# A change to a kernel

A Trainium2 kernel in Tile for eight cores. Each change is traced through the code before it is run; then its result is given, and at the end why.

## The inputs

From the reference program:

~~~python
D_MODEL = 1024
BATCH = 1
SEQ = 256
DEPTH = 1
SSM_GROUP = 16
N_SSM_GROUPS = 32
SSM_WIDTH = SSM_GROUP * N_SSM_GROUPS
SSM_STATE = 64
DT_MIN = 0.001
DT_MAX = 0.1
N_HEADS = 8
HEAD_DIM = 64
ATTN_WIDTH = N_HEADS * HEAD_DIM
MOBA_BLOCK = 256
MOBA_TOPK = 3
Q_CHUNK = 128
ROPE_THETA = 10000.0
D_FF = 2816
RMS_EPS = 1e-6
NEG_INF = -1e30
IN_WIDTH = SSM_WIDTH + 3 * ATTN_WIDTH + 2 * D_MODEL
kernel_name = "hybrid_s5_moba_macaron_block"
_drawn_inputs = setup_float32
def setup_float32(seed: int = 0) -> dict:
    key = jax.random.key(0)
    ks = iter(jax.random.split(key, 40))
    def nrm(shape, scale):
        return jax.random.normal(next(ks), shape, jnp.float32) * scale
    def gain(shape):
        return 1.0 + nrm(shape, 0.01)
    G, P, Hg = N_SSM_GROUPS, SSM_STATE, SSM_GROUP
    a_im_base = jnp.pi * jnp.arange(P, dtype=jnp.float32)
    return {
        "x": nrm((BATCH, SEQ, D_MODEL), 1.0),
        "ffn1_norm": gain((DEPTH, D_MODEL)),
        "ffn1_w_gate": nrm((DEPTH, D_MODEL, D_FF), D_MODEL ** -0.5),
        "ffn1_w_up": nrm((DEPTH, D_MODEL, D_FF), D_MODEL ** -0.5),
        "ffn1_w_down": nrm((DEPTH, D_FF, D_MODEL), D_FF ** -0.5),
        "mix_norm": gain((DEPTH, D_MODEL)),
        "w_in": nrm((DEPTH, D_MODEL, IN_WIDTH), D_MODEL ** -0.5),
        "ssm_a_re": -0.5 + nrm((DEPTH, G, P), 0.01),
        "ssm_a_im": a_im_base + nrm((DEPTH, G, P), 0.01),
        "ssm_b_re": nrm((DEPTH, G, P, Hg), (2.0 * Hg) ** -0.5),
        "ssm_b_im": nrm((DEPTH, G, P, Hg), (2.0 * Hg) ** -0.5),
        "ssm_c_re": nrm((DEPTH, G, Hg, P), (2.0 * P) ** -0.5),
        "ssm_c_im": nrm((DEPTH, G, Hg, P), (2.0 * P) ** -0.5),
        "ssm_d": nrm((DEPTH, SSM_WIDTH), 1.0),
        "ssm_log_dt": jax.random.uniform(next(ks), (DEPTH, G), jnp.float32, math.log(DT_MIN), math.log(DT_MAX)),
        "glu_w": nrm((DEPTH, SSM_WIDTH, SSM_WIDTH), SSM_WIDTH ** -0.5),
        "glu_b": nrm((DEPTH, SSM_WIDTH), 0.01),
        "w_branch_ssm": nrm((DEPTH, SSM_WIDTH, D_MODEL), SSM_WIDTH ** -0.5),
        "w_branch_attn": nrm((DEPTH, ATTN_WIDTH, D_MODEL), ATTN_WIDTH ** -0.5),
        "w_out": nrm((DEPTH, D_MODEL, D_MODEL), D_MODEL ** -0.5),
        "ffn2_norm": gain((DEPTH, D_MODEL)),
        "ffn2_w_gate": nrm((DEPTH, D_MODEL, D_FF), D_MODEL ** -0.5),
        "ffn2_w_up": nrm((DEPTH, D_MODEL, D_FF), D_MODEL ** -0.5),
        "ffn2_w_down": nrm((DEPTH, D_FF, D_MODEL), D_FF ** -0.5),
        "final_norm": gain((D_MODEL,)),
    }
def setup_float32(seed=0):
    import zlib
    import numpy as np
    out = dict(_drawn_inputs(seed))
    spreads = {}
    factors = {'ffn1_norm': 8.0,
     'mix_norm': 8.0,
     'ssm_a_re': 64.0,
     'ssm_a_im': 41.36,
     'ssm_b_re': 60.816,
     'ssm_b_im': 59.384,
     'ssm_c_re': 59.76,
     'ssm_c_im': 59.6,
     'ssm_log_dt': 43.208,
     'glu_b': 200.0,
     'ffn2_norm': 199.436,
     'final_norm': 184.773}
    for name, (base, spread) in spreads.items():
        noise = np.random.default_rng([zlib.crc32(name.encode()), seed]).standard_normal(out[name].shape)
        drawn = base * np.exp(spread * noise) if base else spread * noise
        out[name] = __import__('jax').numpy.asarray(drawn.astype(out[name].dtype))
    for name, factor in factors.items():
        out[name] = (out[name] * factor).astype(out[name].dtype)
    return out
def setup_inputs():
    return {k: jnp.asarray(v).astype(jnp.bfloat16) for k, v in setup_float32(0).items()}
~~~

## The kernel

This version passes the check below. Parts that the changes do not touch are left out, as marked.

~~~python
import math
import ml_dtypes
import numpy as np
import concourse.bass as bass
import concourse.tile as tile
from concourse import mybir
_N_CORES = 8
ALL = ("core_a", "core_b", "hbm")
BF = mybir.dt.bfloat16
F32 = mybir.dt.float32
AF = mybir.ActivationFunctionType
OP = mybir.AluOpType
AX = mybir.AxisListType
D = 1024
T = 256
KT = 8
FF = 352
NJ = 22
TC = 4
NB = T // TC
# ... lines 21 to 23 left out
TWO_PI = 6.2831849
# ... lines 25 to 48 left out
def _rope_tables():
# ... lines 50 to 52 left out
    ang = (inv[:, None] * pos[None, :]).astype(np.float32)
# ... lines 54 to 60 left out
def kernel(tc, ins, outs):
    nc = tc.nc
    out = outs[0]
    V, S, G, PE, SP = nc.vector, nc.scalar, nc.gpsimd, nc.tensor, nc.sync
    groups = [list(range(8))]
    NK = TC + 1
    with (
        tc.sbuf_pool(name="c", bufs=1) as sb,
        tc.psum_pool(name="ps", bufs=1) as pp,
        tc.manual_schedule(),
    ):
# ... lines 72 to 78 stand in the diff
            if op1 is None:
                return (e or V).tensor_scalar(out=o, in0=a, scalar1=s1, scalar2=None, op0=op0)
            return (e or V).tensor_scalar(out=o, in0=a, scalar1=s1, scalar2=s2, op0=op0, op1=op1)
        def mm(o, l, r, st, sp):
            return PE.matmul(o, lhsT=l, rhs=r, start=st, stop=sp)
        def after(dma, inst):
            tc.add_manual_dep(dma.ins, inst.ins.name, mybir.DependencyInfo(mybir.DependencyClass.Sync, mybir.DependencyReason.DATA), reason="load order")
        ones = sbt([128, 256], BF, "ones")
# ... lines 87 to 94 stand in the diff
        scr = sbt([128, 16], F32, "scr")
        a_in = sbt([128, 2, 2], BF, "a_in")
        b_in = sbt([128, 2, 2, 16], BF, "b_in")
        c_in = sbt([64, 2, 2, 64], BF, "c_in")
        ldt = sbt([128, 2], BF, "ldt")
        d_in = sbt([64, 1], BF, "d_in")
        glub = sbt([128, 4], BF, "glub")
        g1 = sbt([128, KT], BF, "g1")
        gains = sbt([128, 2], BF, "gains")
        fgb = sbt([128, 128], BF, "fgb")
        x_sb = sbt([128, 2, D], BF, "x_sb")
        xo_sb = sbt([128, 2, 128], BF, "xo_sb")
        wg = [sbt([128, KT, FF], BF, f"wg{i}") for i in range(2)]
        wu = [sbt([128, KT, FF], BF, f"wu{i}") for i in range(2)]
        wd = [sbt([128, 11, 256], BF, f"wd{i}") for i in range(2)]
        win = sbt([128, KT, 4, 64], BF, "win")
# ... lines 111 to 113 left out
        wba = sbt([128, 4, 128], BF, "wba")
        wo = sbt([128, KT, 128], BF, "wo")
        rope = sbt([128, 2, T], BF, "rope")
        rope_d = nc.inline_tensor(_rope_tables(), name="rope_tab")
        Z = sbt([128, 2, TC, 2, 4, 16], BF, "Z")
# ... lines 119 to 124 left out
        hall = [sbt([128, 11, 2, T], BF, f"hall{i}") for i in range(2)]
        xg1 = sbt([128, KT, T], BF, "xg1")
        ssa = sbt([8, T], BF, "ssa")
        yall = sbt([128, 4, T], BF, "yall")
        oall = sbt([128, 4, T], BF, "oall")
# ... lines 130 to 137 stand in the diff
            return SP.dma_start(out=(wg if nm == "gate" else wu)[i][:, a:a + n], in_=src[:, a:a + n])
        def load_d(i, Rs=range(8), eng=None):
            vd = ins[f"ffn{i+1}_w_down"][0].rearrange("(R j q e) c -> R q j (e c)", R=8, j=11, q=16)
            return [(eng or SP).dma_start(out=wd[i][16 * R:16 * R + 16], in_=vd[R]) for R in Rs]
        def load_win(s):
            return SP.dma_start(out=win[:, :, s, :], in_=vw[:, :, bass.ds(pid * 64 + 512 * s, 64)])
        def load_wga(s):
            return SP.dma_start(out=wga[:, :, s, :], in_=vw[:, :, bass.ds(pid * 128 + 2048 + 1024 * s, 128)])
        SP.dma_start(out=x_sb[:, 0, :], in_=ins["x"][0, 0:128, :])
        SP.dma_start(out=x_sb[:, 1, :], in_=ins["x"][0, 128:256, :])
        for a, n in ((0, 1), (1, 1), (2, 2), (4, 2), (6, 2)):
            load_w(0, "gate", a, n)
        for a in range(0, KT, 2):
            load_w(0, "up", a, 2)
# ... lines 152 to 161 stand in the diff
        G.memset(onesf[:], 1.0)
        G.affine_select(out=identf[:], in_=onesf[:], pattern=[[1, 128]], compare_op=OP.is_equal, fill=0.0, base=0, channel_multiplier=-1)
        vl = ins["ssm_log_dt"][0].rearrange("(r g) -> g r", g=2)
        for g in range(2):
            (G if g == 0 else S).dma_start(out=ldt[g * 64:(g + 1) * 64, :], in_=vl[g:g + 1, :].broadcast_to([64, 2]))
        for ci_, nm in enumerate(("re", "im")):
            (G if ci_ == 0 else S).dma_start(out=a_in[:, ci_, :], in_=ins["ssm_a_" + nm][0].rearrange("a b -> (a b)").rearrange("(r q) -> q r", r=2))
        G.dma_start(out=g1[:], in_=ins["ffn1_norm"][0].rearrange("(p j) -> p j", j=KT))
        nscr = [0]
        def warm_act(func, dep):
            i = nscr[0]
            nscr[0] += 1
            n = dep.shape[0]
            S.activation(out=scr[0:n, i:i + 1], in_=dep, func=func, scale=0.0, bias=onec[0:n, 0:1])
        def warm_pe(n, cols=256, dep=None):
            pw = bank([128, 256], F32, f"pw{nscr[0]}")
            nscr[0] += 1
            for i in range(n):
                mm(pw[:, 0:cols], ones[:, 0:128], (dep if dep is not None else ones[:])[:, 0:cols], True, True)
# ... lines 181 to 185 left out
        G.affine_select(out=mask[:], in_=mask[:], pattern=[[-1, 128]], compare_op=OP.is_ge, fill=NEG, base=0, channel_multiplier=1)
        for ci_, nm in enumerate(("re", "im")):
            G.dma_start(out=b_in[:, ci_], in_=ins["ssm_b_" + nm][0].rearrange("a b h -> (a b) h").rearrange("(r q) h -> q r h", r=2))
            vc = ins["ssm_c_" + nm][0].rearrange("g h p -> (g h) p")
            G.dma_start(out=c_in[:, ci_], in_=vc.unsqueeze(1).broadcast_to([64, 2, 64]))
        V.memset(Z[:], 0.0)
        V.memset(Gk[:], 0.0)
# ... lines 193 to 201 stand in the diff
                s = sems.pop(0)
                inc = cc.remote_dma_broadcast_einops(dst, src, remote_sem=s, repeat=pattern, sizes=sizes)
                tr = cc.last_trigger
                cc.wait_inc(s, inc, acquire=[dst])
                return tr
            def spread(dst, src, q, j):
                return bcast(dst, src, "R (q j) f -> S (R q) j f", q=q, j=j)
            def rsq(o, i):
                S.activation(out=o, in_=i, func=AF.Abs_reciprocal_sqrt, scale=1.0 / D, bias=epsc[0:o.shape[0], 0:1])
# ... lines 211 to 215 left out
            mk = t("mk", [128, 2, NK])
            ang, ra, ck = t("ang", [128, 2, 2, NK]), t("ra", [128, 2, 2, NK]), t("ck", [128, 2, 2, NK])
            nck = t("nck", [128, 2, NK])
            bang, rb = t("bang", [128, 2, 2, NB]), t("rb", [128, 2, 2, NB])
            EF = t("EF", [128, 2, 2 * NB], BF)
            bb = t("bb", [128, 2, 2, 16])
            t1, t2 = t("t1", [128, 2, 2, 16]), t("t2", [128, 2, 2, 16])
            q1, q2 = t("q1", [128, 2, 2, TC, 16]), t("q2", [128, 2, 2, TC, 16])
# ... lines 224 to 241 left out
            def setup_b():
# ... lines 243 to 247 left out
                tt(th4[:], th4[:], rr[:], OP.subtract, e=G)
                tt(ang[:], ang[:], ra[:], OP.subtract, e=G)
            def setup_b2(n):
                if n == 0:
                    tt(bang[:, 1], kb(NB), b2(th4[:], NB), OP.mult)
                    V.reciprocal(den[:], den[:])
                    ts(bang[:, 0], bang[:, 1], 0.25, OP.add)
# ... lines 255 to 271 stand in the diff
                tt(fi[:], fb[:], den[:], OP.mult)
            def b3(ap2):
                return ap2.unsqueeze(2).broadcast_to([128, 2, 16])
            def bk(ap, n):
                return ap.unsqueeze(2).broadcast_to([128, 2, n, 16])
# ... lines 277 to 279 left out
            def setup_d():
                for c, (p, q, op) in enumerate(PL):
                    tt(t1[:, c], b3(frr[:]), b_in[:, p], OP.mult)
                    tt(t2[:, c], b3(fi[:]), b_in[:, q], OP.mult)
                for c, (p, q, op) in enumerate(PL):
                    tt(bb[:, c], t1[:, c], t2[:, c], op)
# ... lines 286 to 296 stand in the diff
                    PE.transpose(pc[:, c, :], c_in[:, c].rearrange("p a b -> p (a b)"), ident[0:64, 0:64])
                for hf in range(2):
                    sl = slice(hf * 64, hf * 64 + 64)
                    pv_ = pc[:].rearrange("p c (r g h) -> p c r g h", r=2, g=2)
                    S.activation(out=cs[sl], in_=pv_[sl, :, :, hf, :], func=AF.Copy)
            def setup_e():
                g0 = None
                for c in range(2):
                    i = tt(r1[:, c], bk(cs[:, 0], NK), kc(ck[:, 0] if c == 0 else nck[:], NK), OP.mult, e=G)
# ... lines 306 to 313 stand in the diff
            def setup_z(pr):
                pz = bank([64, TC, 2, 128], BF, f"pz{pr}")
                for k in range(TC):
                    for c in range(2):
                        PE.transpose(pz[:, k, c, :], Z[:, pr, k, c].rearrange("p a b -> p (a b)"), ident[:])
                V.tensor_copy(out=ZT[:, pr], in_=pz[:])
            def setup_k():
                pk = bank([64, TC, 64], F32, "pk")
                n = 0
                for pr in range(2):
                    for c in range(2):
                        mm(pk[:], Z[:, pr, 0, c].rearrange("p a b -> p (a b)"), Gk[:, pr, c, 0:TC].rearrange("p k a b -> p k (a b)"), n == 0, False)
                        n += 1
                mm(pk[:, 0], dI[:], ident[0:64, 0:64], False, True)
                S.activation(out=Kt[:], in_=pk[:], func=AF.Copy)
            xT = sbt([128, KT, T], BF, "xT")
            ss0 = sbt([128, 2], F32, "ss0")
            junk = sbt([128, D], BF, "junk")
            junk2 = sbt([128, D], BF, "junk2")
            g1f = sbt([128, KT], F32, "g1f")
# ... lines 334 to 339 stand in the diff
            S.activation(out=dt_[:], in_=ldt[:], func=AF.Exp)
            S.activation(out=junk[:], in_=x_sb[:, 1, :], func=AF.Square, accum_out=ss0[:, 1:2])
            pts = []
            for h in range(2):
                pt = bank([128, KT, 128], BF, f"pt{h}")
                pts.append(pt)
                xv = x_sb[:, h, :].rearrange("p (c j) -> p j c", j=KT)
                for j in range(KT):
                    PE.transpose(pt[:, j, :], xv[:, j, :], ident[:])
            def evac(h, a, n):
                hs = slice(h * 128, (h + 1) * 128)
                tt(xT[:, a:a + n, hs], pts[h][:, a:a + n, :], g1f[:, a:a + n].unsqueeze(2).broadcast_to([128, n, 128]), OP.mult)
            evac(0, 0, 2)
# ... lines 353 to 384 stand in the diff
                    S.activation(out=gs[q][0:m], in_=gf[q][0:m], func=AF.Silu)
# ... lines 386 to 420 stand in the diff
                        if n in hooks:
                            hooks[n]()
                    for q, k0, k1 in uorder:
                        part(wu[i], pu_, q, k0, k1)
                    setup_b2(0)
                    f_g(0)
                    f_g(1)
                    setup_b2(1)
                    f_u(0)
                    f_g(2)
                    f_h(0)
# ... lines 432 to 460 stand in the diff
                o = sbt([128, T], F32, name)
                rsq(o[:], p[:])
# ... lines 463 to 482 stand in the diff
            df = sbt([64, 1], F32, "df")
# ... lines 484 to 506 stand in the diff
            SP.dma_start(out=glw[:], in_=ins["glu_w"][0].rearrange("(p j) c -> p j c", j=4))
# ... lines 508 to 541 stand in the diff
            def bc2(ap):
                return ap.unsqueeze(1).broadcast_to([128, 2, 2 * NB])
            tt(VE[:], pVv, bc2(EF[:, 0]), OP.mult)
            tt(VF[:], pVv, bc2(EF[:, 1]), OP.mult)
            W_ = sbt([128, 2, 2 * NB], F32, "W_")
            tt(W_[:, 0], VE[:, 0], VF[:, 1], OP.add)
            tt(W_[:, 1], VE[:, 1], VF[:, 0], OP.subtract)
# ... lines 549 to 560 stand in the diff
            pqs = bank([128, T], F32, "pqs")
            mm(pqs[:], perm[:], q_sb[:], True, True)
            S.activation(out=qs[:], in_=pqs[:], func=AF.Copy)
            tt(qb[:], qs[:], rn[:, 1], OP.mult, e=G)
# ... lines 565 to 570 left out
            tt(ZE[:], z_[:], bc2(EF[:, 0]), OP.mult)
            tt(ZF[:], z_[:], bc2(EF[:, 1]), OP.mult)
            zr = lambda Z_, c: Z_[:, c].rearrange("p (r j) -> p r j", r=2)[:, :, 0:NB - 1]
            tt(SS[:, 0, :, 1:NB], zr(ZE, 0), zr(ZF, 1), OP.subtract)
# ... lines 575 to 586 stand in the diff
                        mm(py[:, tI, :], Gk[:, pr, c, tI + 1].rearrange("p a b -> p (a b)"), SS[:, c, pr, :], False, tI == TC - 1 and pr == 1 and c == 1)
            y_sb = sbt([64, NB, TC], BF, "y_sb")
            gy = S.activation(out=y_sb[:], in_=py[:].rearrange("p a b -> p b a"), func=AF.Gelu_apprx_tanh)
            try_ = spread(yall[:], y_sb[:].rearrange("p a b -> p (a b)"), 16, 4)
            L = load_w(1, "gate", 0, 4)
            after(L, gy)
# ... lines 593 to 595 left out
            P = sbt([128, 2, T], BF, "P")
            nmx = sbt([128, 2], F32, "nmx")
            sm = sbt([128, 2], F32, "sm")
            pSs = [bank([128, T], F32, f"pS{h}") for h in range(2)]
            mm(pSs[0][:, 0:128], qr[:, 0:128], kr[:, 0:128], True, False)
            mm(pSs[0][:, 0:128], ident[:], mask[:], False, True)
# ... lines 602 to 618 stand in the diff
            def glu_mm(j2):
                pz_ = bank([128, T], F32, f"pzz{j2}")
# ... lines 621 to 683 stand in the diff
                rsq(inv2t[:], p2[:])
# ... lines 685 to 720 stand in the diff
~~~

## The check

Each version is built for the chip and then run in the instruction-level simulator with its race detector on. The run must end, and the outputs must be finite and agree with the reference within bounds. A version can fail by a data race, a semaphore race, a deadlock, NaN or inf, wrong values, a read of memory that it has not written, or a refusal by the build. The simulator fills memory that was never written with NaN and refuses most reads of bytes that still belong to an earlier tile. Tile gives a tile its slot at its first write; tiles of one tag take their slots in the order in which the code first writes them, while other ready work may be reordered; a deadlock over slots is found when the kernel is built.

## Change 1, to the kernel above

~~~diff
--- before.py
+++ after.py
@@ -72,7 +72,9 @@
         def sbt(shape, dt, name):
             return sb.tile(shape, dt, name=name)
         def bank(shape, dt, name):
-            return pp.tile(shape, dt, name=name, tag="bank", bufs=8)
+            return pp.tile(shape, dt, name=name, tag="bank", bufs=6)
+        def accb(shape, dt, name):
+            return pp.tile(shape, dt, name=name, tag="acc", bufs=2)
         def tt(o, a, b, op, e=None):
             return (e or V).tensor_tensor(out=o, in0=a, in1=b, op=op)
         def ts(o, a, s1, op0, s2=None, op1=None, e=None):
@@ -87,8 +89,9 @@
         identf = sbt([128, 128], F32, "identf")
         onesf = sbt([128, 128], F32, "onesf")
         ident = sbt([128, 128], BF, "ident")
+        ident2f = sbt([128, 128], F32, "ident2f")
+        ident4f = sbt([128, 128], F32, "ident4f")
         ident2 = sbt([128, 128], BF, "ident2")
-        ident4 = sbt([128, 128], BF, "ident4")
         mask = sbt([128, 128], BF, "mask")
         epsc = sbt([128, 1], F32, "epsc")
         onec = sbt([128, 1], F32, "onec")
@@ -130,8 +133,9 @@
         mall = sbt([128, KT, T], BF, "mall")
         xg2 = sbt([128, KT, T], BF, "xg2")
         ssb = sbt([8, T], BF, "ssb")
-        xf = sbt([128, KT, T + 2], BF, "xf")
-        shared = [hall[0], hall[1], xg1, ssa, yall, oall, mall, xg2, ssb, xf]
+        xf = [sbt([128, KT, 128], BF, f"xf{h}") for h in range(2)]
+        sf = [sbt([128, KT], F32, f"sf{h}") for h in range(2)]
+        shared = [hall[0], hall[1], xg1, ssa, yall, oall, mall, xg2, ssb, xf[0], xf[1], sf[0], sf[1]]
         vw = ins["w_in"][0].rearrange("(p j) c -> p j c", j=KT)
         def load_w(i, nm, a, n):
             src = ins[f"ffn{i+1}_w_{nm}"][0].rearrange("(p j) c -> p j c", j=KT)
@@ -152,10 +156,8 @@
         pid = SP.partition_id()
         vx = ins["x"][0].rearrange("(h p) d -> p h d", h=2)
         SP.dma_start(out=xo_sb[:], in_=vx[:, :, bass.ds(pid * 128, 128)])
-        load_d(0)
         load_win(0)
-        SP.dma_start(out=gains[:, 0:1], in_=ins["mix_norm"][0].rearrange("(p o) -> p o", o=1))
-        SP.dma_start(out=d_in[:], in_=ins["ssm_d"][0].rearrange("(p o) -> p o", o=1))
+        load_d(0, range(0, 6))
         V.memset(ones[:], 1.0)
         V.memset(epsc[:], EPS)
         V.memset(onec[:], 1.0)
@@ -193,9 +195,10 @@
         V.tensor_copy(out=ident[:], in_=identf[:])
         ts(ident2[:], identf[:], 2.0, OP.mult)
         V.tensor_copy(out=kk[:], in_=kki[:])
-        ts(ident4[:], identf[:], 4.0, OP.mult)
+        G.tensor_scalar(out=ident4f[:], in0=identf[:], scalar1=4.0, scalar2=None, op0=OP.mult)
+        G.tensor_scalar(out=ident2f[:], in0=identf[:], scalar1=2.0, scalar2=None, op0=OP.mult)
         warm_pe(14)
-        NS = 16
+        NS = 23
         with tc.collective(replica_groups=groups, shared_outs=[t[:] for t in shared], sems=NS) as cc:
             sems = list(cc.sems)
             def bcast(dst, src, pattern, **sizes):
@@ -255,17 +258,20 @@
                 else:
                     ts(rb[:], bang[:], MAGIC, OP.add, MAGIC, OP.subtract)
                     tt(bang[:], bang[:], rb[:], OP.subtract)
+            def setup_cb0():
+                S.activation(out=ck[:], in_=ang[:], func=AF.Sin, scale=TWO_PI)
+                S.activation(out=EF[:], in_=bang[:].rearrange("p a b c -> p a (b c)"), func=AF.Sin, scale=TWO_PI)
+                for c in range(2):
+                    tt(ck[:, c], ck[:, c], mk[:], OP.mult)
+                ts(nck[:], ck[:, 1], -1.0, OP.mult)
             def setup_cb():
                 ni = ck[:, 1, :, 1]
-                for c in range(2):
-                    tt(ck[:, c], ck[:, c], mk[:], OP.mult)
                 ts(gm[:, 0:1], gains[:, 0:1], 0.5, OP.mult)
                 ts(nr[:], ck[:, 0, :, 1], 1.0, OP.subtract)
                 tt(tmq[:], ni, ai, OP.mult)
                 tt(fb[:], ni, ar, OP.mult)
                 tt(fa[:], nr[:], ar, OP.mult)
                 tt(tmp[:], nr[:], ai, OP.mult)
-                ts(nck[:], ck[:, 1], -1.0, OP.mult)
                 tt(fa[:], fa[:], tmq[:], OP.add)
                 tt(fb[:], fb[:], tmp[:], OP.subtract)
                 tt(frr[:], fa[:], den[:], OP.mult)
@@ -286,11 +292,12 @@
                 for c, (p, q, op) in enumerate(PL):
                     tt(q1[:, c], bk(bb[:, p], TC), kc(ck[:, 0, :, 0:TC], TC), OP.mult)
                     tt(q2[:, c], bk(bb[:, q], TC), kc(ck[:, 1, :, 0:TC], TC), OP.mult)
+                setup_d2(0)
+            def setup_d2(pr):
                 for c, (p, q, op) in enumerate(PL):
                     for hf in range(2):
                         sl = slice(hf * 64, hf * 64 + 64)
-                        for pr in range(2):
-                            tt(Z[sl, pr, :, c, 2 * pr + hf, :], q1[sl, c, pr], q2[sl, c, pr], op)
+                        tt(Z[sl, pr, :, c, 2 * pr + hf, :], q1[sl, c, pr], q2[sl, c, pr], op)
             def setup_c1():
                 pc = bank([128, 2, 64], BF, "pc")
                 for c in range(2):
@@ -306,8 +313,8 @@
                     g0 = g0 or i
                     tt(r2[:, c], bk(cs[:, 1], NK), kc(ck[:, 1 - c], NK), OP.mult, e=G)
                 return g0
-            def setup_f(c, e):
-                for hf in range(2):
+            def setup_f(c, e, hfs=range(2)):
+                for hf in hfs:
                     sl = slice(hf * 64, hf * 64 + 64)
                     for pr in range(2):
                         tt(Gk[sl, pr, c, :, 2 * pr + hf, :], r1[sl, c, pr], r2[sl, c, pr], OP.subtract, e=e)
@@ -334,6 +341,7 @@
             gm = sbt([128, 2], F32, "gm")
             V.tensor_copy(out=g1f[:], in_=g1[:])
             dg = sbt([128, 2, 128], F32, "dg")
+            perm = sbt([128, 128], BF, "perm")
             inv0 = sbt([128, T], F32, "inv0")
             xoT = sbt([128, T], BF, "xoT")
             S.activation(out=junk[:], in_=x_sb[:, 0, :], func=AF.Square, accum_out=ss0[:, 0:1])
@@ -353,32 +361,42 @@
             tt(ard[:], ar, dt_[:], OP.mult)
             tt(mk[:], kb(NK), b2(ard[:], NK), OP.mult)
             S.activation(out=mk[:], in_=mk[:], func=AF.Exp)
+            for b_ in range(4):
+                G.tensor_copy(out=perm[:, 32 * b_:32 * b_ + 32], in_=ident[:, 32 * (b_ ^ 1):32 * (b_ ^ 1) + 32])
             setup_a()
             setup_b()
             evac(1, 0, 2)
             evac(0, 2, 3)
             evac(1, 2, 3)
+            evac(0, 5, 3)
+            rsq(ss0[:], ss0[:])
+            warm_act(AF.Silu, ss0[:, 0:1])
+            load_d(0, range(6, 8), eng=S)
             for h in range(2):
                 ts(dg[:, h], identf[:], ss0[:, h:h + 1], OP.mult)
-            evac(0, 5, 3)
             evac(1, 5, 3)
             def inv0_step():
-                pinv = bank([128, T], F32, "pinv")
+                pinv = accb([128, T], F32, "pinv")
                 for h in range(2):
                     mm(pinv[:, h * 128:(h + 1) * 128], onesf[:], dg[:, h], True, True)
-                rsq(inv0[:], pinv[:])
+                S.activation(out=inv0[:], in_=pinv[:], func=AF.Copy)
             M = [128, 128, 96]
             last_h = [None]
             def ffn(i, xin, inv, gorder, uorder, hooks):
-                pg = [bank([128, T], F32, f"pg{i}{q}") for q in range(3)]
-                pu_ = [bank([128, T], F32, f"pu{i}{q}") for q in range(3)]
+                if i == 0:
+                    pg = [bank([128, T], F32, f"pg{i}{q}") for q in range(3)]
+                    pu_ = [bank([128, T], F32, f"pu{i}{q}") for q in range(3)]
+                else:
+                    pgu = [bank([128, T], F32, f"p{'gu'[w]}{i}{q}") for q in range(3) for w in range(2)]
+                    pg, pu_ = pgu[0::2], pgu[1::2]
+                HV = ((0, 128), (128, 128))
                 gs, us, gf = [[sbt([128, T], F32, f"{n}{i}{q}") for q in range(3)] for n in ("gs", "us", "gf")]
                 hh = [sbt([128, T], BF, f"hh{i}{q}") for q in range(3)]
                 trig = []
-                def part(W, P_, q, k0, k1):
+                def part(W, P_, q, k0, k1, a=0, n=T):
                     m = M[q]
                     for k in range(k0, k1):
-                        mm(P_[q][0:m, :], W[:, k, 128 * q:128 * q + m], xin[:, k, :], k == 0, k == KT - 1)
+                        mm(P_[q][0:m, a:a + n], W[:, k, 128 * q:128 * q + m], xin[:, k, a:a + n], k == 0, k == KT - 1)
                 def f_g(q):
                     m = M[q]
                     tt(gf[q][0:m], pg[q][0:m], inv[0:m], OP.mult)
@@ -386,35 +404,40 @@
                 def f_u(q):
                     m = M[q]
                     tt(us[q][0:m], gs[q][0:m], inv[0:m], OP.mult)
-                def f_h(q):
-                    m = M[q]
-                    last_h[0] = tt(hh[q][0:m], us[q][0:m], pu_[q][0:m], OP.mult)
+                def send_h(q, a, n):
                     s_h = sems.pop(0)
                     tot = 0
-                    jj = m // 32
+                    jj = M[q] // 32
                     for e in range(2):
-                        tot += cc.remote_dma_broadcast_einops(hall[i][:, 4 * q:4 * q + jj, e, :], hh[q][e:m:2, :], remote_sem=s_h,
+                        tot += cc.remote_dma_broadcast_einops(hall[i][:, 4 * q:4 * q + jj, e, a:a + n], hh[q][e:M[q]:2, a:a + n], remote_sem=s_h,
                                                               repeat="R (j q) f -> S (R q) j f", sizes=dict(q=16, j=jj))
                     trig.append(cc.last_trigger)
-                    cc.wait_inc(s_h, tot, acquire=[hall[i][:, 4 * q:4 * q + jj]])
+                    cc.wait_inc(s_h, tot, acquire=[hall[i][:, 4 * q:4 * q + jj, :, a:a + n]])
+                def f_h(q, halves=((0, T),)):
+                    m = M[q]
+                    for a, n in halves:
+                        tt(hh[q][0:m, a:a + n], us[q][0:m, a:a + n], pu_[q][0:m, a:a + n], OP.mult)
+                        send_h(q, a, n)
                 if gorder is None:
-                    part(wg[i], pg, 0, 0, 4)
+                    part(wg[i], pg, 0, 0, 8, 0, 128)
+                    part(wu[i], pu_, 0, 0, 8, 0, 128)
+                    part(wg[i], pg, 0, 0, 8, 128, 128)
                     hooks[0]()
-                    part(wg[i], pg, 0, 4, 8)
+                    part(wu[i], pu_, 0, 0, 8, 128, 128)
                     f_g(0)
+                    f_u(0)
+                    f_h(0)
                     part(wg[i], pg, 1, 0, 8)
                     f_g(1)
-                    part(wu[i], pu_, 0, 0, 8)
-                    f_u(0)
-                    f_h(0)
-                    part(wg[i], pg, 2, 0, 8)
-                    f_g(2)
                     part(wu[i], pu_, 1, 0, 8)
                     f_u(1)
                     f_h(1)
-                    part(wu[i], pu_, 2, 0, 8)
+                    part(wg[i], pg, 2, 0, 8)
+                    f_g(2)
+                    part(wu[i], pu_, 2, 0, 8, 0, 128)
+                    part(wu[i], pu_, 2, 0, 8, 128, 128)
                     f_u(2)
-                    f_h(2)
+                    f_h(2, HV)
                 else:
                     for n, (q, k0, k1) in enumerate(gorder):
                         part(wg[i], pg, q, k0, k1)
@@ -432,29 +455,31 @@
                     f_u(1)
                     f_h(1)
                     f_u(2)
-                    f_h(2)
+                    setup_cb0()
+                    f_h(2, HV)
                 return trig
+            HS = (slice(0, 128), slice(128, 256))
             def emit_x(pd, scale, gcol, dst, ssdst, name, mid=None):
                 pay = sbt([128, T], BF, name + "pay")
-                ts(pay[:], pd[:], gm[:, gcol:gcol + 1], OP.mult)
                 sq = sbt([128, T], BF, name + "sq")
-                S.activation(out=sq[:], in_=pd[:], func=AF.Square, scale=scale)
-                spread(dst[:], pay[:], 16, 8)
-                if mid:
-                    mid(0)
+                xs = sbt([128, T], F32, name + "xs")
+                for h in range(2):
+                    ts(pay[:, HS[h]], pd[h][:], gm[:, gcol:gcol + 1], OP.mult)
+                    S.activation(out=sq[:, HS[h]], in_=pd[h][:], func=AF.Square, scale=scale)
+                    spread(dst[:, :, HS[h]], pay[:, HS[h]], 16, 8)
+                    if h == 0:
+                        S.activation(out=xs[:, HS[h]], in_=pd[h][:], func=AF.Copy, scale=scale)
+                    if mid:
+                        mid(h)
                 pss = bank([1, T], F32, name + "pss")
                 mm(pss[:], ones[:, 0:1], sq[:], True, True)
                 ssr = sbt([1, T], BF, name + "ssr")
                 tr = S.activation(out=ssr[:], in_=pss[:], func=AF.Copy)
-                warm_act(AF.Abs_reciprocal_sqrt, ssr[:, 0:1])
                 bcast(ssdst[:], ssr[:], "R o f -> S (R o) f")
+                S.activation(out=xs[:, HS[1]], in_=pd[1][:], func=AF.Copy, scale=scale)
                 if mid:
-                    mid(1)
-                hi = sbt([128, T], BF, name + "hi")
-                lo = sbt([128, T], BF, name + "lo")
-                ts(hi[:], pd[:], scale, OP.mult)
-                V.scalar_tensor_tensor(out=lo[:], in0=pd[:], scalar=scale, in1=hi[:], op0=OP.mult, op1=OP.subtract)
-                return hi, lo, tr
+                    mid(2)
+                return xs, tr
             def inv_bcast(ss, name):
                 p = bank([128, T], F32, name + "p")
                 mm(p[:], ones[0:8, 0:128], ss[:], True, True)
@@ -463,20 +488,18 @@
                 return o
             gord = [(q, k0, k1) for k0, k1 in ((0, 1), (1, 2), (2, 4)) for q in range(3)] + [(0, 4, 5), (1, 4, 5), (2, 4, 5), (0, 5, 8), (1, 5, 8), (2, 5, 8)]
             uord = [(0, 0, 8), (1, 0, 8), (2, 0, 8)]
-            trs = ffn(0, xT, inv0, gord, uord, {8: inv0_step})
-            S.activation(out=ck[:], in_=ang[:], func=AF.Sin, scale=TWO_PI)
-            S.activation(out=EF[:], in_=bang[:].rearrange("p a b c -> p a (b c)"), func=AF.Sin, scale=TWO_PI)
+            trs = ffn(0, xT, inv0, gord, uord, {11: inv0_step})
+            setup_c1()
             po = bank([128, T], BF, "po")
             for h in range(2):
                 PE.transpose(po[:, h * 128:(h + 1) * 128], xo_sb[:, h, :], ident[:])
-            setup_c1()
             S.activation(out=xoT[:], in_=po[:], func=AF.Copy)
             setup_cb()
             ge = setup_e()
             L = load_win(1)
             after(L, ge)
-            load_win(2)
-            SP.dma_start(out=rope[:], in_=rope_d[:, :].rearrange("p (s t) -> p s t", s=2))
+            SP.dma_start(out=gains[:, 0:1], in_=ins["mix_norm"][0].rearrange("(p o) -> p o", o=1))
+            SP.dma_start(out=d_in[:], in_=ins["ssm_d"][0].rearrange("(p o) -> p o", o=1))
             setup_d()
             setup_f(0, G)
             tt(sc[:], scz[:], mk[:, :, TC:TC + 1].unsqueeze(1).broadcast_to([128, 2, 2, NB]), OP.mult, e=G)
@@ -484,23 +507,34 @@
             S.activation(out=df[:], in_=d_in[:], func=AF.Copy)
             dI = sbt([64, 64], BF, "dI")
             S.activation(out=dI[:], in_=identf[0:64, 0:64], func=AF.Copy, scale=df[:, 0:1])
-            pd1 = bank([128, T], F32, "pd1")
+            warm_act(AF.Abs_reciprocal_sqrt, df[:, 0:1])
+            pd1 = [accb([128, 128], F32, f"pd1{h}") for h in range(2)]
+            def down1(h, c0, c1):
+                for c in range(c0, c1):
+                    mm(pd1[h][:], wd[0][:, c // 2, (c % 2) * 128:(c % 2) * 128 + 128], hall[0][:, c // 2, c % 2, HS[h]], c == 0, c == NJ - 1)
             warm_pe(4)
-            for c in range(NJ):
-                if c == 8:
-                    mm(pd1[:], ident2[:], xoT[:], False, False)
-                    warm_pe(1)
-                mm(pd1[:], wd[0][:, c // 2, (c % 2) * 128:(c % 2) * 128 + 128], hall[0][:, c // 2, c % 2, :], c == 0, c == NJ - 1)
+            down1(0, 0, 8)
+            down1(1, 0, 8)
+            for h in range(2):
+                mm(pd1[h][:], ident2[:], xoT[:, HS[h]], False, False)
+            warm_pe(1)
+            for h in range(2):
+                down1(h, 8, 16)
+                down1(h, 16, NJ)
             def x1_mid(n):
                 if n == 0:
-                    setup_f(1, V)
+                    setup_d2(1)
+                    setup_f(1, G, [0])
+                elif n == 1:
+                    setup_f(1, G, [1])
                     setup_z(0)
                 else:
                     setup_z(1)
-                    setup_k()
-            x1hi, x1lo, tr1 = emit_x(pd1, 0.5, 0, xg1, ssa, "x1", x1_mid)
-            L = load_win(3)
+            x1s, tr1 = emit_x(pd1, 0.5, 0, xg1, ssa, "x1", x1_mid)
+            L = load_win(2)
             after(L, tr1)
+            SP.dma_start(out=rope[:], in_=rope_d[:, :].rearrange("p (s t) -> p s t", s=2))
+            load_win(3)
             load_wga(0)
             SP.dma_start(out=glub[:], in_=ins["glu_b"][0].rearrange("(p j) -> p j", j=4))
             load_wga(1)
@@ -508,34 +542,36 @@
             SP.dma_start(out=wba[:], in_=ins["w_branch_attn"][0].rearrange("(p j) c -> p j c", j=4))
             SP.dma_start(out=wbs[:], in_=ins["w_branch_ssm"][0].rearrange("(p j) c -> p j c", j=4))
             SP.dma_start(out=wo[:], in_=ins["w_out"][0].rearrange("(p j) c -> p j c", j=KT))
-            perm = sbt([128, 128], BF, "perm")
-            for b_ in range(4):
-                G.tensor_copy(out=perm[:, 32 * b_:32 * b_ + 32], in_=ident[:, 32 * (b_ ^ 1):32 * (b_ ^ 1) + 32])
-            warm_pe(2)
-            inv1 = inv_bcast(ssa, "inv1")
             pu = bank([64, T], F32, "pu")
             for k in range(KT):
-                mm(pu[:], win[:, k, 0, :], xg1[:, k, :], k == 0, k == KT - 1)
+                mm(pu[:, HS[0]], win[:, k, 0, :], xg1[:, k, HS[0]], k == 0, k == KT - 1)
+            inv1 = inv_bcast(ssa, "inv1")
+            for k in range(KT):
+                mm(pu[:, HS[1]], win[:, k, 0, :], xg1[:, k, HS[1]], k == 0, k == KT - 1)
             u_sb = sbt([64, NB, TC], BF, "u_sb")
             tt(u_sb[:].rearrange("p a b -> p (a b)"), pu[:], inv1[0:64], OP.mult)
-            pqk = bank([128, T], F32, "pqk")
-            def qk(k0, k1):
-                for k in range(k0, k1):
-                    mm(pqk[:], win[:, k, 1:3, :], xg1[:, k, :], k == 0, k == KT - 1)
-            qk(0, 3)
+            setup_k()
             pV = bank([128, 2, 2, NB], F32, "pV")
             for pr in range(2):
                 for c in range(2):
                     for s_ in range(TC):
                         mm(pV[:, c, pr, :], ZT[:, pr, TC - 1 - s_, c, :], u_sb[:, :, s_], s_ == 0, s_ == TC - 1)
-            qk(3, 8)
-            pv = bank([128, 2, 64], F32, "pv")
+            q_sb = sbt([128, T], BF, "q_sb")
+            pqk = bank([128, T], F32, "pqk")
+            for k in range(KT):
+                mm(pqk[:], win[:, k, 1:3, :], xg1[:, k, :], k == 0, k == KT - 1)
+            S.activation(out=q_sb[:], in_=pqk[:], func=AF.Copy)
+            pv = bank([128, 130], F32, "pv")
             for h in range(2):
                 for k in range(KT):
-                    mm(pv[:, h, :], xg1[:, k, h * 128:(h + 1) * 128], win[:, k, 3, :], k == 0, k == KT - 1)
-            pvT = bank([128, 2], F32, "pvT")
-            for h in range(2):
-                mm(pvT[:, h:h + 1], inv1[:, h * 128:(h + 1) * 128], identf[:, 0:1], True, True)
+                    mm(pv[:, h * 64:h * 64 + 64], xg1[:, k, HS[h]], win[:, k, 3, :], k == 0, k == KT - 1)
+            for h in range(2):
+                mm(pv[:, 128 + h:129 + h], inv1[:, HS[h]], identf[:, 0:1], True, True)
+            inv1t = sbt([128, 2], F32, "inv1t")
+            S.activation(out=inv1t[:], in_=pv[:, 128:130], func=AF.Copy)
+            v_sb = sbt([128, 2, 64], BF, "v_sb")
+            for h in range(2):
+                S.activation(out=v_sb[:, h], in_=pv[:, h * 64:h * 64 + 64], func=AF.Copy, scale=inv1t[:, h:h + 1])
             VE = sbt([128, 2, 2 * NB], BF, "VE")
             VF = sbt([128, 2, 2 * NB], BF, "VF")
             pVv = pV[:].rearrange("p c r j -> p c (r j)")
@@ -549,12 +585,10 @@
             z_ = sbt([128, 2, 2 * NB], BF, "z_")
             V.tensor_tensor_scan(out=z_[:].rearrange("p a b -> p (a b)"), data0=sc[:].rearrange("p a b c -> p (a b c)"),
                                  data1=W_[:].rearrange("p a b -> p (a b)"), initial=0.0, op0=OP.mult, op1=OP.add)
-            q_sb = sbt([128, T], BF, "q_sb")
             qs = sbt([128, T], BF, "qs")
             qa = sbt([128, T], BF, "qa")
             qb = sbt([128, T], BF, "qb")
             rn = sbt([128, 2, T], BF, "rn")
-            S.activation(out=q_sb[:], in_=pqk[:], func=AF.Copy)
             for s_ in range(2):
                 tt(rn[:, s_], rope[:, s_], inv1[:], OP.mult, e=G)
             tt(qa[:], q_sb[:], rn[:, 0], OP.mult, e=G)
@@ -575,12 +609,15 @@
             tt(SS[:, 1, :, 1:NB], zr(ZF, 0), zr(ZE, 1), OP.add)
             py = bank([64, TC, NB], F32, "py")
             pgt = bank([128, 2, T], F32, "pgt")
-            def gates(w):
-                for k in range(KT):
+            gt = sbt([128, 2, T], F32, "gt")
+            sg = sbt([128, 2, T], BF, "sg")
+            def gates(w, k0=0, k1=KT):
+                for k in range(k0, k1):
                     mm(pgt[:, w, :], wga[:, k, w, :], xg1[:, k, :], k == 0, k == KT - 1)
             for tI in range(TC):
                 for s_ in range(tI + 1):
                     mm(py[:, tI, :], Kt[:, tI - s_, :], u_sb[:, :, s_], tI == 0 and s_ == 0, False)
+            gates(0, 0, 5)
             for tI in range(TC):
                 for pr in range(2):
                     for c in range(2):
@@ -602,17 +639,13 @@
             mm(pSs[1][:, 0:128], qr[:, 128:256], kr[:, 0:128], True, True)
             mm(pSs[1][:, 128:256], qr[:, 128:256], kr[:, 128:256], True, False)
             mm(pSs[1][:, 128:256], ident[:], mask[:], False, True)
-            gates(0)
+            gates(0, 5)
+            tt(gt[:, 0], pgt[:, 0], inv1[:], OP.mult)
             gates(1)
             for h in range(2):
                 nk = 128 * (h + 1)
                 V.tensor_reduce(out=nmx[:, h:h + 1], in_=pSs[h][:, 0:nk], axis=AX.X, op=OP.max, negate=True)
                 S.activation(out=P[:, h, 0:nk], in_=pSs[h][:, 0:nk], func=AF.Exp, bias=nmx[:, h:h + 1], accum_out=sm[:, h:h + 1])
-            inv1t = sbt([128, 2], F32, "inv1t")
-            V.tensor_copy(out=inv1t[:], in_=pvT[:])
-            v_sb = sbt([128, 2, 64], BF, "v_sb")
-            for h in range(2):
-                ts(v_sb[:, h], pv[:, h], inv1t[:, h:h + 1], OP.mult)
             yg = sbt([128, 4, T], BF, "yg")
             tz = sbt([128, 4, T], BF, "tz")
             pzs = []
@@ -621,63 +654,83 @@
                 pzs.append(pz_)
                 for j in range(4):
                     mm(pz_[:], glw[:, j, :].rearrange("p (q c) -> p c q", c=4)[:, j2, :], yall[:, j, :], j == 0, j == 3)
+            glubh = sbt([128, 4], F32, "glubh")
+            ts(glubh[:], glub[:], 0.5, OP.mult)
+            def tz_(j2):
+                S.activation(out=tz[:, j2], in_=pzs[j2][:], func=AF.Tanh, bias=glubh[:, j2:j2 + 1], scale=0.5)
+            def yg_(j2):
+                V.scalar_tensor_tensor(out=yg[:, j2], in0=tz[:, j2], scalar=1.0, in1=yall[:, j2], op0=OP.add, op1=OP.mult)
             pT = bank([128, 2, T], BF, "pT")
             PT = sbt([128, 2, T], BF, "PT")
-            for h in range(2):
+            def nrm(h):
                 nk = 128 * (h + 1)
                 V.reciprocal(sm[:, h:h + 1], sm[:, h:h + 1])
                 ts(P[:, h, 0:nk], P[:, h, 0:nk], sm[:, h:h + 1], OP.mult)
+            def trp(h):
                 for kt in range(h + 1):
-                    PE.transpose(pT[:, kt, h * 128:(h + 1) * 128], P[:, h, kt * 128:(kt + 1) * 128], ident[:])
+                    PE.transpose(pT[:, kt, HS[h]], P[:, h, kt * 128:(kt + 1) * 128], ident[:])
             glu_mm(0)
-            V.tensor_copy(out=PT[:, 0], in_=pT[:, 0])
-            V.tensor_copy(out=PT[:, 1, 128:256], in_=pT[:, 1, 128:256])
-            gt = sbt([128, 2, T], F32, "gt")
-            sg = sbt([128, 2, T], BF, "sg")
-            tt(gt[:], pgt[:], inv1[:].unsqueeze(1).broadcast_to([128, 2, T]), OP.mult)
-            S.activation(out=sg[:], in_=gt[:], func=AF.Tanh, scale=0.5)
+            nrm(0)
+            trp(0)
             po_ = bank([64, T], F32, "po_")
-            mm(po_[:, 0:128], v_sb[:, 0], PT[:, 0, 0:128], True, True)
-            mm(po_[:, 128:256], v_sb[:, 0], PT[:, 0, 128:256], True, False)
-            mm(po_[:, 128:256], v_sb[:, 1], PT[:, 1, 128:256], False, True)
             o_sb = sbt([64, T], BF, "o_sb")
-            go = V.tensor_copy(out=o_sb[:], in_=po_[:])
-            tro = spread(oall[:], o_sb[:], 16, 4)
+            tt(gt[:, 1], pgt[:, 1], inv1[:], OP.mult)
+            nrm(1)
+            V.tensor_copy(out=PT[:, 0, HS[0]], in_=pT[:, 0, HS[0]])
+            trp(1)
+            mm(po_[:, HS[0]], v_sb[:, 0], PT[:, 0, HS[0]], True, True)
+            V.tensor_copy(out=PT[:, :, HS[1]], in_=pT[:, :, HS[1]])
+            glu_mm(1)
+            V.tensor_copy(out=o_sb[:, HS[0]], in_=po_[:, HS[0]])
+            spread(oall[:, :, HS[0]], o_sb[:, HS[0]], 16, 4)
+            mm(po_[:, HS[1]], v_sb[:, 0], PT[:, 0, HS[1]], True, False)
+            mm(po_[:, HS[1]], v_sb[:, 1], PT[:, 1, HS[1]], False, True)
+            go = V.tensor_copy(out=o_sb[:, HS[1]], in_=po_[:, HS[1]])
+            spread(oall[:, :, HS[1]], o_sb[:, HS[1]], 16, 4)
             L = load_w(1, "up", 0, 4)
             after(L, go)
             load_w(1, "up", 4, 4)
-            glubh = sbt([128, 4], F32, "glubh")
-            ts(glubh[:], glub[:], 0.5, OP.mult)
-            ts(sg[:, 1], sg[:, 1], 2.0, OP.mult, 2.0, OP.add)
-            ts(gm[:, 1:2], gains[:, 1:2], 0.25, OP.mult)
-            for j2 in range(1, 4):
+            for j2 in range(2, 4):
                 glu_mm(j2)
+            tz_(0)
+            tz_(1)
+            S.activation(out=sg[:], in_=gt[:], func=AF.Tanh, scale=0.5)
+            tz_(2)
+            tz_(3)
+            warm_act(AF.Abs_reciprocal_sqrt, tz[:, 3, 0:1])
             for j2 in range(4):
-                S.activation(out=tz[:, j2], in_=pzs[j2][:], func=AF.Tanh, bias=glubh[:, j2:j2 + 1], scale=0.5)
-                V.scalar_tensor_tensor(out=yg[:, j2], in0=tz[:, j2], scalar=1.0, in1=yall[:, j2], op0=OP.add, op1=OP.mult)
-            px2 = bank([128, T], F32, "px2")
-            mm(px2[:], ident4[:], x1hi[:], True, False)
-            mm(px2[:], ident4[:], x1lo[:], False, False)
+                yg_(j2)
+                if j2 == 1:
+                    ts(sg[:, 1], sg[:, 1], 2.0, OP.mult, 2.0, OP.add)
+                    ts(gm[:, 1:2], gains[:, 1:2], 0.25, OP.mult)
+            px2 = [accb([128, 128], F32, f"px2{h}") for h in range(2)]
+            for h in range(2):
+                mm(px2[h][:], ident4f[:], x1s[:, HS[h]], True, False)
             pa = bank([128, T], F32, "pa")
-            pb = bank([128, T], F32, "pb")
+            pb = [bank([128, 128], F32, f"pb{h}") for h in range(2)]
             for j in range(4):
                 mm(pa[:], wbs[:, j, :], yg[:, j, :], j == 0, j == 3)
-            for j in range(4):
-                mm(pb[:], wba[:, j, :], oall[:, j, :], j == 0, j == 3)
+            for h in range(2):
+                for j in range(4):
+                    mm(pb[h][:], wba[:, j, :], oall[:, j, HS[h]], j == 0, j == 3)
             m1 = sbt([128, T], BF, "m1")
             m2 = sbt([128, T], BF, "m2")
             mg = sbt([128, T], BF, "mg")
             V.scalar_tensor_tensor(out=m1[:], in0=sg[:, 0], scalar=1.0, in1=pa[:], op0=OP.add, op1=OP.mult)
-            tt(m2[:], sg[:, 1], pb[:], OP.mult)
-            tt(mg[:], m1[:], m2[:], OP.add)
-            trm = spread(mall[:], mg[:], 16, 8)
+            for h in range(2):
+                tt(m2[:, HS[h]], sg[:, 1, HS[h]], pb[h][:], OP.mult)
+                tt(mg[:, HS[h]], m1[:, HS[h]], m2[:, HS[h]], OP.add)
+                spread(mall[:, :, HS[h]], mg[:, HS[h]], 16, 8)
             warm_pe(8, dep=mg[:])
-            for k in range(KT):
-                mm(px2[:], wo[:, k, :], mall[:, k, :], False, k == KT - 1)
-            x2hi, x2lo, tr2 = emit_x(px2, 0.25, 1, xg2, ssb, "x2")
+            for h in range(2):
+                for k in range(KT):
+                    mm(px2[h][:], wo[:, k, :], mall[:, k, HS[h]], False, k == KT - 1)
+            x2s, tr2 = emit_x(px2, 0.25, 1, xg2, ssb, "x2")
             L = load_d(1)[0]
             after(L, tr2)
-            warm_pe(6, dep=x2hi[:])
+            pd2 = [accb([128, 128], F32, f"pd2{h}") for h in range(2)]
+            for h in range(2):
+                mm(pd2[h][:], x2s[:, HS[h]], ident2f[:], True, False)
             inv2 = []
             def inv2_step():
                 mm(p2[:], ones[0:8, 0:128], ssb[:], True, True)
@@ -685,36 +738,27 @@
             p2 = bank([128, T], F32, "inv2p")
             inv2t = sbt([128, T], F32, "inv2")
             ffn(1, xg2, inv2t, None, None, {0: inv2_step})
-            pd2 = [bank([128, 128], F32, f"pd2{h}") for h in range(2)]
-            for h in range(2):
-                hs = slice(h * 128, (h + 1) * 128)
-                mm(pd2[h][:], x2hi[:, hs], ident2[:], True, False)
-                mm(pd2[h][:], x2lo[:, hs], ident2[:], False, False)
-            for c in range(NJ):
+            def down2(h, c0, c1):
+                for c in range(c0, c1):
+                    mm(pd2[h][:], hall[1][:, c // 2, c % 2, HS[h]], wd[1][:, c // 2, (c % 2) * 128:(c % 2) * 128 + 128], False, c == NJ - 1)
+            for c0 in (0, 8, 16):
                 for h in range(2):
-                    mm(pd2[h][:], hall[1][:, c // 2, c % 2, h * 128:(h + 1) * 128], wd[1][:, c // 2, (c % 2) * 128:(c % 2) * 128 + 128], False, c == NJ - 1)
-            pay = sbt([128, T + 2], BF, "x3pay")
+                    down2(h, c0, min(c0 + 8, NJ))
+            pay = sbt([128, T], BF, "x3pay")
             sq3 = sbt([128, 128], F32, "x3sq")
             ssl = sbt([128, 2], F32, "ssl")
-            def sq_(h):
+            for h in range(2):
+                V.scalar_tensor_tensor(out=pay[:, HS[h]], in0=pd2[h][:], scalar=0.5, in1=fgb[:], op0=OP.mult, op1=OP.mult)
+                bcast(xf[h][:], pay[:, HS[h]], "R p f -> S p R f")
                 S.activation(out=sq3[:], in_=pd2[h][:], func=AF.Square, scale=0.5, accum_out=ssl[:, h:h + 1])
-            def pay_(h):
-                V.scalar_tensor_tensor(out=pay[:, h * 128:(h + 1) * 128], in0=pd2[h][:], scalar=0.5, in1=fgb[:], op0=OP.mult, op1=OP.mult)
-            sq_(0)
-            pay_(1)
-            sq_(1)
-            pay_(0)
-            V.tensor_copy(out=pay[:, T:T + 2], in_=ssl[:])
-            bcast(xf[:], pay[:], "R p f -> S p R f")
+                bcast(sf[h][:].unsqueeze(2), ssl[:, h:h + 1], "R p f -> S p R f")
             ss3 = sbt([128, 2], F32, "ss3")
-            V.tensor_reduce(out=ss3[:], in_=xf[:, :, T:T + 2].rearrange("p r s -> p s r"), axis=AX.X, op=OP.add)
             inv3 = sbt([128, 2], F32, "inv3")
-            rsq(inv3[:], ss3[:])
             for h in range(2):
                 of = sbt([128, KT, 128], BF, f"of{h}")
-                for a, n in ((0, 5), (5, 3)):
-                    if a == 0:
-                        ts(of[:, a:a + n], xf[:, a:a + n, h * 128:(h + 1) * 128], inv3[:, h:h + 1], OP.mult)
-                    else:
-                        S.activation(out=of[:, a:a + n], in_=xf[:, a:a + n, h * 128:(h + 1) * 128], func=AF.Copy, scale=inv3[:, h:h + 1])
-                SP.dma_start(out=out[0, h * 128:(h + 1) * 128, :], in_=of[:].rearrange("p a b -> p (a b)"))
+                V.tensor_reduce(out=ss3[:, h:h + 1], in_=sf[h][:], axis=AX.X, op=OP.add)
+                rsq(inv3[:, h:h + 1], ss3[:, h:h + 1])
+                S.activation(out=of[:, 5:8], in_=xf[h][:, 5:8], func=AF.Copy, scale=inv3[:, h:h + 1])
+                ts(of[:, 0:5], xf[h][:, 0:5], inv3[:, h:h + 1], OP.mult)
+                SP.dma_start(out=out[0, HS[h], 0:640], in_=of[:, 0:5].rearrange("p a b -> p (a b)"))
+                (SP if h == 0 else S).dma_start(out=out[0, HS[h], 640:1024], in_=of[:, 5:8].rearrange("p a b -> p (a b)"))
~~~

### Trace

1. The hunks in order.
 - `bank` drops to `bufs=6`; a new tag `acc` has `bufs=2`.
 - `ident4` goes; `ident2f` and `ident4f` (F32) come.
 - `xf` splits into two [128,8,128] BF tiles, and `sf` (two [128,8] F32) joins `shared`.
 - Early SP loads: `load_d(0)` keeps rows 0–5; the DMAs into `gains[:, 0:1]` and `d_in` leave this place.
 - Pool builds `ident4f`/`ident2f`; `NS` goes from 16 to 23.
 - `setup_cb0` takes the two Sin activations, the `ck` scaling and `nck`; `setup_cb` keeps the rest.
 - `setup_d2(pr)` and `setup_f(c, e, hfs)` split Z and Gk by part.
 - `perm` moves earlier; `rsq(ss0)` now precedes `dg`; `inv0` becomes a Copy of `pinv`, which moves to `acc`.
 - `ffn` sends in halves; `emit_x` works on two `acc` tiles and returns F32 `xs`.
 - After ffn 0: `setup_c1`, `po`, `xoT`, `setup_cb`, `setup_e`, `load_win(1)`, then the `gains[:, 0:1]` and `d_in` DMAs.
 - `pd1`, `pu`, `pqk`, `pv`, gates, softmax, GLU, branches, `px2`, `pd2` and the output are reordered or split.

2. PSUM tags. Are there 8 banks in all? 6 + 2 = 8, each slot one bank. The widest tiles are `pgt` [128,2,256] F32 = 2048 B and `pz` 4·2·128·2 = 2048 B, one bank each. `pv` is 130·4 = 520 B. It fits.

3. `acc` rotation. First writes run `pinv`, `pd10`, `pd11`, `px20`, `px21`, `pd20`, `pd21`. `pinv` is released by `S.activation(out=inv0[:], in_=pinv[:], func=AF.Copy)`, before `pd11` needs a slot. `pd1` is released by the `pay`, `sq` and `xs` reads in `emit_x`, all written before `px2`. `px2` is released likewise before `pd2`. No cycle.

4. `bank` rotation in the densest place. First writes: `py`, `pgt`, `pS0`, `pS1`, `pzz0`, `pT` fill six slots. `po_` needs one; `py` ended at `gy`, ahead of it. `pzz1`..`pzz3` need three: `pS0` and `pS1` end at the Exps, and `pgt` ends at `tt(gt[:, 1], pgt[:, 1], ...)`, all earlier in the code. `pa`, `pb0` and `pb1` follow the ends of `pT`, `po_` and `pzz0`. In the second ffn there are `pg10`, `pu10`, `p2`, `pg11`, `pu11`, `pg12`, `pu12`, seven tiles; the seventh can take the slot of `pg10` or `p2`, both read by earlier lines. No slot deadlock on the printed lines.

5. Accumulation groups in one bank. The Trainium skill's PSUM page says that `first_mm` clears the bits of the whole bank over the quadrants written. In `part(..., 0, 128)` then `part(..., 128, 128)`, does the second start destroy an open group? The first group has reached k = 7 before the second begins, so nothing is still to be added. The same holds for `pu` and for `pgt`: `gates(0, 0, 5)`, `gates(0, 5)`, then `gates(1)`. In `po_`, the first half ends with `True, True`. Closed.

6. `pd1`: c = 0 starts each half in its own bank, then 1..7, then `mm(pd1[h][:], ident2[:], xoT[:, HS[h]], False, False)`, then 8..15, and 16..21 with stop at c = 21. All 22 blocks are covered once. `down2` covers (0,8), (8,16), (16,22) after the F32 seed with start. The seed `x2s.T @ 2I`, later halved, gives the residual.

7. Semaphores. Pops: ffn 0 gives 1+1+2 = 4; ffn 1 gives 4; two `emit_x` give 3 each = 6; `y_sb` 1; `o_sb` 2; `mg` 2; the final part 4. The sum is 23 = `NS`. The earlier code pops 3+3+2+2+1+1+1+1 = 14 against 16, so two were spare; the ten shared tiles are all accounted for by those sends.

8. `rsq(ss0[:], ss0[:])` precedes `ts(dg[:, h], identf[:], ss0[:, h:h + 1], OP.mult)`. Column t of `pinv` is then the inverse norm, and Copy suffices. `inv0_step` hangs on index 11; `gord` has 9 + 6 = 15 entries, so it fires, before `f_g(0)` reads `inv0`.

9. The moved setup. Does `setup_cb0` run before its results are read? It is called inside ffn 0 before `f_h(2, HV)`. `setup_cb` reads `ck` and `setup_e` reads `nck` after ffn 0. `ang` and `bang` are complete by `setup_b2(1)`. Closed.

10. The moved loads. For `d_in`, the reader is `S.activation(out=df[:], in_=d_in[:], func=AF.Copy)`, after `setup_f(0, G)`; the DMA stands before `setup_d()`. Written first.

11. For `gains[:, 0:1]`, which line reads it? `setup_cb` still holds `ts(gm[:, 0:1], gains[:, 0:1], 0.5, OP.mult)` as a context line. The calls after ffn 0 read, in order: `setup_c1()`, `po` and `xoT`, `setup_cb()`, `ge = setup_e()`, `L = load_win(1)`, `after(L, ge)`, and only then `SP.dma_start(out=gains[:, 0:1], in_=ins["mix_norm"]...)`. The old early copy of that DMA is deleted in the hunk that follows `xo_sb`.

12. Could another write fill those bytes first? The printed lines show no other. `gains[:, 1:2]` is the other column, read later for `gm[:, 1:2]`, and its load lies in lines left out; it would not fill column 0. The version before loaded column 0 only by the deleted line, as far as the printed lines show, and a second load of the same column would have had no purpose there.

13. Could the tracking reorder the read behind the DMA? Dependencies follow the traced order: a read followed by a write of the same bytes is a write-after-read, so the DMA is made to wait for the `ts`, not the reverse. `after(L, ge)` ties the preceding SP load only to `ge`, the first multiply of `setup_e`. `gains` is its own `bufs=1` tile with no earlier writer, so VectorE reads 128 unwritten BF values.

14. The consequence. `gm[:, 0:1]` is the scalar in `ts(pay[:, HS[h]], pd[h][:], gm[:, gcol:gcol + 1], OP.mult)` with `gcol` 0; NaN there would fill `xg1` on all cores. The read of unwritten memory comes before any of that.

15. Remaining places, briefly. `perm` reads `ident` after the `tensor_copy` that makes it. `Z` for pr 0 is written in `setup_d` and for pr 1 in `setup_d2(1)`, before `setup_z(1)`. `Gk` c = 1 is written in `x1_mid` before `setup_k`. `ident4f` and `x1s` are both F32 and written. `xf[h]` and `sf[h]` are read after their waits. The Pool instructions added take SBUF operands only.

16. Weighing: slots, accumulation, counts and the other moved reads hold. One fault stands, and on every schedule: `gm[:, 0:1]` is computed from `gains[:, 0:1]` before the only printed DMA that fills it. The forecast is a read of memory never written, met before any NaN reaches an output.

Verdict before the run: it reads memory that it has not written, or goes out of bounds (chance of passing: 4 in 100).

### Result

The version read memory that it had not written, or went out of bounds.

~~~text
concourse.bass_interp.WorkerFailure: Worker process crashed during simulation: 1 (exit code 1), 2 (exit code 1), 3 (exit code 1), 4 (exit code 1), 5 (exit code 1), 6 (exit code 1), 7 (exit code 1), 8 (exit code 1)
Worker 1 raised RuntimeError: Attempt to read data for sbuf tensor gains_120 (id: 24) accessed memory that's uninitialized
(The other workers' errors are in this exception's `raised`, and on stderr.)
~~~

## Trying a fix

Step 11 found it. `gains_120` (id 24) is the tile `gains`; worker 1 is the one printed of eight crashed. The load must precede `setup_cb()` in the code; placed there, it also issues before `load_win(1)` makes SP wait for `ge`. `d_in` is already written before its read.

~~~diff
--- before.py
+++ after.py
@@ -495,9 +495,9 @@
                 PE.transpose(po[:, h * 128:(h + 1) * 128], xo_sb[:, h, :], ident[:])
             S.activation(out=xoT[:], in_=po[:], func=AF.Copy)
+            SP.dma_start(out=gains[:, 0:1], in_=ins["mix_norm"][0].rearrange("(p o) -> p o", o=1))
             setup_cb()
             ge = setup_e()
             L = load_win(1)
             after(L, ge)
-            SP.dma_start(out=gains[:, 0:1], in_=ins["mix_norm"][0].rearrange("(p o) -> p o", o=1))
             SP.dma_start(out=d_in[:], in_=ins["ssm_d"][0].rearrange("(p o) -> p o", o=1))
             setup_d()
~~~

With the DMA traced before `setup_cb()`, the `ts` into `gm[:, 0:1]` becomes a read after a write and waits for the load. The move adds no tile, count or semaphore, and SP waits for nothing new. The remaining risk is a second fault behind the crash, in the half sends, the `acc` tiles or the final sums; the 23 semaphores and the slot order recount cleanly, so a pass is likely. Chance of passing: 82 in 100.

The patched version passed the check.

The pass confirms the cause: the load traced before `setup_cb()` is enough, and nothing else stopped the simulated check; the patched version was not run on a chip. The patch cures the fault. It gives up only the place of this DMA behind the SP wait for `ge`; the `d_in` load stays late. Moving the `ts` into `gm[:, 0:1]` behind the late DMA, ahead of `emit_x`, would be another place.

## Why change 1 failed

The deciding rule is Tile's tracking of accesses in the order in which the code is traced, together with the checker's refusal of unwritten bytes. Before the change, the early load into column 0, traced ahead of the `ts`, protected that line. A chip would be harmed too (not run): SBUF would give whatever it held, and stale bytes would scale every x1 payload in place of the mix norm's gains.

The trace in hindsight. The forecast was right. Step 11 decided it by listing the calls in order, and step 13 settled that the late DMA cannot be pulled ahead of the read.

Step 7 holds in its account of the old budget too: the earlier code pops 3 per ffn (6), 2 per `emit_x` (4), and one each for `yall`, `oall`, `mall` and `xf` (4), which is 14. Its claim that "the ten shared tiles are all accounted for by those sends" speaks of the old list; the new list has thirteen. The new count of 23 holds.

Step 2 names `pgt` and `pz` as the widest tiles and misses `pt0` and `pt1`, [128,8,128] BF, which also take 2048 B; they fit one bank too, so its conclusion stands.

Step 12 rested in part on left-out lines. The message names only the tile, but together with the pass after the load of column 0 was moved it settles that doubt: no hidden line filled column 0 before the read. The patched version's pass bears out step 16: no second fault showed behind the first in the check.

To carry over. When a load is moved later in a Tile kernel, find every read of its destination, including those inside helper functions, and place the load ahead of the line that calls the helper, since a read traced first will not wait for it.
